# Hybrid attention, gated recurrence and FFN block with split float32 matmuls

A Trainium2 kernel in Tile, and a series of changes to it. Each change is traced through the code, then its result is given.

The kernel normalises its input, runs rotary attention and a gated recurrence, mixes the two branches and finishes with a feed-forward layer. Weights stream from HBM into three `raw` slots of `stream` and, for the units in `extra`, one more slot of the current stage pool; `nc.scalar` rounds them to a high part and `nc.vector` takes the remainder, so that the tensor engine adds high and low products in PSUM. `Block` steps multiply directly, while the `Wide` steps marked 7 also multiply sums of blocks; `sums_before` prepares some of the weight sums in DRAM with accumulating DMAs. Evacuations, attention heads and the recurrence are Python generators that the lanes and several queues interleave with the matmul steps. Tiles of one tag share a fixed number of slots, and tracked reads and writes of each tile order the engines.

## The inputs

The reference program's inputs, by name, type and shape:

~~~text
x: float32 [1, 256, 2048]
w_in: float32 [1, 2048, 17408]
w_attn_branch: float32 [1, 1024, 2048]
w_hgrn_branch: float32 [1, 1024, 2048]
w_mix_out: float32 [1, 2048, 2048]
hgrn_lower_bounds: float32 [2, 1024]
hgrn_norm_gain: float32 [1, 1024]
norm_mix_pre: float32 [1, 2048]
norm_mix_post: float32 [1, 2048]
w_ffn_gate_up: float32 [1, 2048, 11264]
w_ffn_down: float32 [1, 5632, 2048]
norm_ffn_pre: float32 [1, 2048]
norm_ffn_post: float32 [1, 2048]
~~~

## The kernel

This version passes the check below. Parts that the changes do not touch are left out, as marked.

~~~python
from collections import deque
from contextlib import ExitStack
import numpy as np
import concourse.bacc as bacc
import concourse.bass as bass
import concourse.tile as tile
from concourse import mybir
from concourse._compat import with_exitstack
from concourse.bass_utils import run_bass_kernel_spmd
from concourse.masks import make_identity
F32 = mybir.dt.float32
F32R = mybir.dt.float32r
I32 = mybir.dt.int32
AF = mybir.ActivationFunctionType
OP = mybir.AluOpType
P = 128
S = 256
D = 2048
KD = D // P
FF = 5632
KF = FF // P
HD = 128
HW = 1024
EPS = 1e-6
QSCALE = HD ** -0.5
LEVELS = (1, 2, 4, 8, 16, 32)
COL_Q, COL_K, COL_V = 0, 3072, 6144
COL_QR, COL_FR, COL_IR, COL_GR = 9216, 10240, 11264, 12288
COL_GA, COL_GB = 13312, 15360
X7, H7 = tuple(range(5)), tuple(range(5))
MIX = [[(3, 0), (4, 0), (5, 0), (0, 1), (6, 0), (1, 1), (2, 0), (7, 0)],
       [(3, 0), (4, 0), (0, 1), (5, 0), (1, 1), (2, 0), (6, 0), (7, 0)]]
def order(steps):
    k = steps.count("7")
    return [(steps[:i].count(x) + k * (x == "8"), int(x == "7")) for i, x in enumerate(steps)]
EARLY = [order(x) for x in ["88878878", "87878787"] + ["87877877"] * 6 + ["88787787", "88787878"]]
FFN = [order(x) for x in ["88878787"] + ["87877877", "87877877", "87877877", "87877877", "87877877", "87877877", "87877877", "87877877", "87877877"]]
DOWN = [[((n + 16 * j) % 22, n in by7) for n in range(KF // 2)] for j, by7 in enumerate( ([4, 6, 8, 10, 12, 14, 16, 18], [0, 2, 4, 6, 8, 10, 12, 14, 16, 18]))]
TURN = 1
PAIRS = ((0, 0), (0, 1)), ((1, 0), (1, 1)), ("p1", "p6"), ("p5", "p7")
N_RAW, N_SPLIT, AHEAD, WARM, BRIDGE, LATER = 3, 3, 2, 8, 6, 16
BY_HAND = (2, 2)
N_F = 13
BESIDE, LAG = (2, 3, 4, 5, 6, 7), 22
WIDE_FQ, FLIP = 2, 1
KEPT_P, KEPT, KEPT_H = (18,), (6, 10), (16,)
READY, PACE, READY_IN, READY_TWICE = {(2, 1), (2, 3), (3, 1), (3, 3), (4, 1), (4, 3), (5, 1), (5, 3), (6, 1), (6, 3), (7, 1), (7, 3), (8, 1), (8, 3), (9, 1), (9, 3), (10, 1), (10, 3), (11, 6), (11, 10), (11, 14), (12, 4), (12, 8), (12, 12), (12, 16)}, (4, 6), ((-5, 0), (2, 110)), ((2, 64),)
class Block:
    def __init__(self, kind, w, nk, col, xs, evac, pre=None, mid=None, post=None):
        self.kind, self.w, self.nk, self.col = kind, w, nk, col
        self.xs, self.evac = xs, evac
        self.pre, self.mid, self.post = pre, mid, post
        self.per = 4 if kind == "W" else 2
        self.width = 1024 // self.per
        self.steps = nk // self.per
        self.banks, self.at, self.side = None, {}, None
class Wide:
    def __init__(self, w, cols, order, xs, seven, evac, prep=None, pre=None, post=None, turn=None):
        self.w, self.cols, self.order, self.xs, self.seven = w, cols, order, xs, seven
        self.evac, self.prep, self.pre, self.post, self.turn = evac, prep, pre, post, turn
        self.last7 = max((i for i, (m, s) in enumerate(order) if s), default=None)
        self.steps = len(order)
        self.bank, self.open, self.rest, self.flip, self.at = {}, set(), None, False, {}
        self.whole = True
class Step:
    def __init__(self, block, i, unit, half):
        self.block, self.i, self.unit, self.half = block, i, unit, half
        self.raw = self.parts = None
# ... lines 69 to 71 left out
def tile_hybrid_block(ctx: ExitStack, tc: tile.TileContext, t, out):
    nc = tc.nc
    PSUM = bass.MemoryType.PSUM
    cpool = ctx.enter_context(tc.tile_pool(name="cpool", bufs=1, reuse_waits="tile"))
    stream = ctx.enter_context(tc.tile_pool(name="stream", bufs=1, reuse_waits="tile"))
    rpool = ctx.enter_context(tc.tile_pool(name="rpool", bufs=1, reuse_waits="tile"))
    hpool = ctx.enter_context(tc.tile_pool(name="hpool", bufs=1, reuse_waits="tile"))
    dram = ctx.enter_context(tc.tile_pool(name="dram", bufs=1, space=bass.MemoryType.DRAM))
    ctx.enter_context(tc.manual_schedule())
    serial = [0]
    def nm(s):
        serial[0] += 1
        return f"{s}_{serial[0]}"
    def rslot(s):
        return rpool.tile([P, 1024], F32R, tag="r", bufs=16, name=nm(s))
    def hslot(s):
        return hpool.tile([P, 2, 512], F32, tag="h", bufs=4, name=nm(s))
    psum = {n: ctx.enter_context(ExitStack()) for n in ("acc", "aux")}
    banks_of = {}
    def banks(n, by):
        if banks_of.get(n, (None, None))[0] != by:
            psum[n].close()
            p = tc.tile_pool(
# ... lines 95 to 99 left out
    def bank_of(n):
        return banks(n, 1).tile([P, 512], F32, tag=n, name=nm(n))
    def pair_of(n):
        return banks(n, 2).tile([P, 2, 512], F32, tag=n, name=nm(n))
    def aux():
        return bank_of("aux")
    def acc_bank():
        return bank_of("acc")
    def p3(s, dtype, n, bufs, tag=None):
        return pool["now"].tile([P, n], dtype, tag=tag or s, bufs=bufs, name=nm(s))
    def four_e():
        return p3("e", F32, 2048, 1).rearrange("p (n c) -> p n c", n=4)
    def small(s, n=8, bufs=6):
        return cpool.tile([P, n], F32, tag=f"small{n}", bufs=bufs, name=nm(s))
    def mm(ps, lhsT, rhs, start, stop):
        nc.tensor.matmul(ps, lhsT, rhs, start=start, stop=stop, skip_group_check=True)
    def rsqrt_mean(dst, ss, n, bias=None):
        w = ss.shape[-1]
        v, y, a = (small(s)[:, :w] for s in ("v", "y", "a"))
# ... lines 119 to 122 left out
        if w == 1:
            nc.vector.scalar_tensor_tensor(out=a, in0=y, scalar=v, in1=y, op0=OP.mult, op1=OP.mult)
        else:
            nc.vector.tensor_mul(a, y, y)
            nc.vector.tensor_mul(a, a, v)
        nc.vector.scalar_tensor_tensor(
            out=dst, in0=a, scalar=1.5, in1=y, op0=OP.add, op1=OP.mult
        )
    stage = ctx.enter_context(ExitStack())
    pool = {}
    def enter(name):
        if name == "late":
            stage.pop_all().close()
        elif pool:
            pool["stack"].close()
        pool["stack"] = stage.enter_context(ExitStack())
        pool["now"] = pool["stack"].enter_context(
            tc.tile_pool(name=name, bufs=1, reuse_waits="tile")
        )
        pool["name"] = name
    kp = stage.enter_context(tc.tile_pool(name="kp", bufs=1, reuse_waits="tile"))
    enter("early")
    warm = kp.tile([P, 512], mybir.dt.bfloat16, name="warm")
    nc.vector.memset(warm, 0.0)
    ones = cpool.tile([P, P], F32R, name="ones")
    ident = cpool.tile([P, P], F32, name="ident")
    make_identity(nc, ident)
    nc.gpsimd.tensor_scalar(ones, ident, 0.0, 1.0, op0=OP.mult, op1=OP.add)
    eps = cpool.tile([P, 2], F32, name="eps")
    nc.gpsimd.memset(eps[:, 0:1], EPS)
    nc.gpsimd.memset(eps[:, 1:2], -0.5 * EPS)
    rowg = pool["now"].tile([48, P], F32, name="rowg")
    nc.scalar.dma_start(rowg[0:16], t["norm_mix_pre"][0].rearrange("(a p) -> a p", p=P))
    nc.scalar.preload_act_table_set("natural_log_exp_and_others")
    colg = cpool.tile([P, 56], F32, name="colg")
    r1c = cpool.tile([P, 2], F32, name="r1c")
    rzc = cpool.tile([P, 2], F32, name="rzc")
    r2c = cpool.tile([P, 2], F32, name="r2c")
    r3c = cpool.tile([P, 2], F32, name="r3c")
    def fslot(s):
        return pool["now"].tile([P, 1024], F32, tag="f", bufs=N_F, name=nm(s))
    def kslot(s):
        return kp.tile([P, 1024], F32, tag="qk", bufs=3, name=nm(s))
    def ptile(s):
        n = {"early": 4, "middle": 5, "late": 2}[pool["name"]]
        return pool["now"].tile([P, 512], F32, tag="p", bufs=n, name=nm(s))
    rowb = kp.tile([P, S], F32, name="rowb")
    cs = kp.tile([P, 2, S], F32, name="cs")
    gainr = kp.tile([P, HW], F32, name="gainr")
    tabs = kp.tile([P, 4, S], F32, name="tabs")
    bounds = kp.tile([P, 64], F32, name="bounds")
    lb, lb1 = bounds[:, :8], bounds[:, 8:16]
    masks = {}
    blocks, seq, units, extra = [], [], [], []
    def add(*args, **kw):
        b = Block(*args, **kw)
        b.unit0 = len(units)
        blocks.append(b)
        for c in range(b.steps):
            if c % 2 == 0:
                units.append([])
            seq.append(Step(b, c, len(units) - 1, c % 2))
            units[-1].append(seq[-1])
    def add_seven(*args, flip, whole=True, stage=None, **kw):
        b = Wide(*args, **kw)
        b.flip, b.whole, b.unit0, b.stage = flip, whole, len(units), stage
        b.plus = stage == "ffn"
        blocks.append(b)
        for i in range(b.steps):
            seq.append(Step(b, i, len(units), 0))
            units.append([seq[-1]])
    def add_wide(w, nk, col, xs, ev):
        for i in range(2):
            add("W", w, nk, col + 256 * i, xs, both_halves(ev, i))
    def both_halves(ev, i):
        def go(banks):
            s = ptile("sum").rearrange("p (h t) -> p h t", h=2)
            for n, ps in enumerate(banks):
                nc.scalar.activation(s[:, n, :], ps[:, S:], AF.Copy)
            for n, ps in enumerate(banks):
                nc.vector.tensor_add(s[:, n, :], ps[:, :S], s[:, n, :])
            yield from ev(i, s)
        return go
    def parts(st):
        return (slice(0, 512), slice(512, 1024)) if st is seq[0] else (slice(0, 1024),)
    def load(u, half):
        if u >= len(units) or half >= len(units[u]):
            return
        st = units[u][half]
        b, i = st.block, st.i
        if half == 0:
            raw = raw_slot(u)
            for x in units[u]:
                x.raw = raw
        if type(b) is Wide:
            m, by7 = b.order[i]
            for g, col in enumerate(b.cols):
                src = b.w[2 * m * P : (2 * m + 2) * P, col : col + 512]
                nc.sync.dma_start(
                    raw[:, g * 1024 : (g + 1) * 1024].rearrange("p (k c) -> p k c", k=2),
                    src.rearrange("(k p) c -> p k c", p=P),
                )
                if g == 0 and by7:
                    rows = b.w[(2 * m + 1) * P : (2 * m + 2) * P, col : col + 512]
                    nc.gpsimd.dma_start(raw[:, :512], rows, accum_op=OP.add)
            return
        st.raw = st.raw[:, half * 1024 : (half + 1) * 1024]
        rows = b.per * P
        src = b.w[i * rows : (i + 1) * rows, b.col : b.col + b.width]
        src = src.rearrange("(k p) c -> p k c", p=P)
        dst = st.raw.rearrange("p (k c) -> p k c", k=b.per)
        n = len(parts(st))
        for x in range(n):
            ks = slice(x * b.per // n, (x + 1) * b.per // n)
            nc.sync.dma_start(dst[:, ks, :], src[:, ks, :])
    def raw_slot(u):
        if any(u in x for x in extra):
            return p3("raw", F32, 2048, 1)
        return stream.tile([P, 2048], F32, tag="raw", bufs=N_RAW, name=nm("raw"))
# ... lines 242 to 254 left out
    def wslot():
        return stream.tile([P, 2048], F32R, tag="w", bufs=N_SPLIT, name=nm("w"))
    def sums_home():
        return [p3(x, F32R, 1536, 1)[:, :1024] for x in ("dh", "dl")]
    def wlow():
        return p3("wl", F32R, 2048, 3)
    def split(st, only=None):
        if type(st.block) is Wide:
            flush([split_wide(st)])
            return
        raw = st.raw
        if st.parts is None:
            w = (st.home or wslot)()
            st.parts = w if type(w) is list else (w[:, :1024], w[:, 1024:])
        wh, wl = st.parts
        for n, k in enumerate(parts(st)):
            if only in (None, n):
                nc.scalar.activation(wh[:, k], raw[:, k], AF.Copy)
                nc.vector.tensor_sub(wl[:, k], raw[:, k], wh[:, k].bitcast(F32))
    def multiply(st, sides=(0, 1)):
        b, c = st.block, st.i
        wh, wl = (w.rearrange("p (k c) -> p k c", k=b.per) for w in st.parts)
        if b.banks is None:
            if b.side:
                pair = pair_of(b.side)
                b.banks = [pair[:, n, :] for n in range(2)]
            else:
                b.banks = [acc_bank() for _ in range(2)]
        for s in sides:
            if s == 1 and c == 0 and b.mid:
                b.mid()
            for kk in range(b.per):
                k = b.per * c + kk
                first, last = k == 0, k == b.nk - 1
                xh, xl, both = b.xs(k)
                if b.kind == "N":
                    ps = b.banks[s]
                    sh, sl = (x[:, s * P : (s + 1) * P] for x in (xh, xl))
                    mm(ps, sh, wh[:, kk, :], first, False)
                    mm(ps, sh, wl[:, kk, :], False, False)
                    mm(ps, sl, wh[:, kk, :], False, last)
                    continue
                h, l = (w[:, kk, s * P : (s + 1) * P] for w in (wh, wl))
                pair = [(b.banks[s], h, both), (b.banks[s][:, :S], l, xh)]
                for i, (ps, x, y) in enumerate(pair if k % 2 == 0 else pair[::-1]):
                    mm(ps, x, y, first and i == 0, last and i == 1)
    def split_wide(st):
        b, raw = st.block, st.raw
        m, by7 = b.order[st.i]
        prep = b.prep(m, by7) if b.prep else iter(())
        next(prep, None)
        hi, lo = wslot(), wlow()
        st.parts = hi, lo
        nc.scalar.activation(hi, raw, AF.Copy)
        yield
        next(prep, None)
        if by7:
            if st.sums is None:
                add_weights(st)
            st.rest = split_sums(st, st.sums, prep)
        yield
        nc.vector.tensor_sub(lo, raw, hi.bitcast(F32))
    def add_weights(st):
        w = st.raw.rearrange("p (n c) -> p n c", n=4)
        st.sums = sums_slot(st)
        d = st.sums.rearrange("p (n c) -> p n c", n=3)
        if st.block.plus:
            nc.vector.tensor_add(d[:, 0], w[:, 0], w[:, 2])
            nc.vector.tensor_sub(d[:, 1], d[:, 0], w[:, 1])
# ... lines 324 to 339 left out
    def get_ready(st):
        st.sums = sums_slot(st)
        nc.sync.dma_start(st.sums, st.ready)
# ... lines 343 to 347 left out
    def sums_before(steps):
        def one(st):
            b = st.block
            m = b.order[st.i][0]
            t00, t01, t10, t11 = (
                b.w[(2 * m + k) * P : (2 * m + k + 1) * P, c : c + 512] for k in range(2) for c in b.cols
            )
            st.ready = dram.tile([P, 1536], F32, name=nm("ready"))
            mid, row, all4 = (st.ready[:, n * 512 : (n + 1) * 512] for n in range(3))
            for dst, src in (row, t00), (mid, t10), (all4, t11):
                nc.gpsimd.dma_start(dst, src)
            for dst, src in (row, t01), (mid, row), (all4, mid):
                for _ in range(PACE[0]):
                    yield
                nc.gpsimd.dma_start(dst, src, accum_op=OP.add)
        going = []
        while steps or going:
            if steps and (len(going) < 1 or all(g[1] >= PACE[1] for g in going)):
                going.append([one(steps.pop(0)), 0])
            for g in list(going):
                g[1] += 1
                if next(g[0], "end") == "end":
                    going.remove(g)
            yield
    def multiply_wide(st, sides=(0, 1), groups=(0, 1)):
        b, i = st.block, st.i
        m, by7 = b.order[i]
        def prod(key, x, w, j, last=False):
            if key not in b.bank:
                side = "aux" if b.flip == (type(key) is not tuple) else "acc"
# ... lines 378 to 389 left out
        def act_of(s, k):
            return [x[:, s * P : (s + 1) * P] for x in b.xs(2 * m + k)[:2]]
# ... lines 392 to 457 left out
    def pair_sums(x, which, store, slot):
        for m in which:
            f = ptile("f").rearrange("p (k t) -> p k t", k=2)
            xs = x.slots[m]
            nc.vector.tensor_add(f, xs[:, :, 0, :].bitcast(F32), xs[:, :, 1, :].bitcast(F32))
            dst = slot().rearrange("p (z n t) -> p z n t", z=2, n=4)
            yield from seven_sums(f, dst)
            store[m] = sums_of(dst)
            yield
    def sums_of(dst):
        return lambda n: (dst[:, 0, n, :], dst[:, 1, n, :])
    class Split:
        def __init__(self, s, nk, slot=rslot):
            self.flat, self.slots, self.there = [], [], set()
            for _ in range(nk // 2 if slot else 0):
                self.grow(slot(s))
        def grow(self, x):
            self.flat.append(x)
            self.slots.append(x.rearrange("p (k z t) -> p k z t", k=2, z=2))
# ... lines 477 to 480 left out
        def f32(self, k):
            return self(k)[0].bitcast(F32)
        def put(self, n, src, timed=False):
            self.high(n, src, timed)
            self.low(n, src, timed)
        def high(self, n, src, timed=False):
            hi = self.slots[n][:, :, 0, :]
            if timed:
                hi, src = by_side(hi), in_time(src)
            nc.scalar.activation(hi, src, AF.Copy)
        def low(self, n, src, timed=False):
            hi, lo = (self.slots[n][:, :, z, :] for z in range(2))
            if timed:
# ... lines 494 to 496 left out
        def after(self, q):
# ... lines 498 to 501 left out
            return x
        def turned(self, src, n0, n):
            for i in range(n):
                ps = aux()
                for kk in range(2):
                    for b in range(2):
                        at = kk * S + b * P
                        c = (2 * i + kk) * P
                        nc.tensor.transpose(ps[:, at : at + P], src[:, b, c : c + P], ident)
                yield
                self.put(n0 + i, ps.rearrange("p (k t) -> p k t", k=2))
    def transpose_in(src, gcol, dst, c, apart=False):
        ps = []
        for k in (2 * c, 2 * c + 1):
# ... lines 516 to 524 left out
        def high(kk):
            k = 2 * c + kk
            nc.scalar.activation(dst(k)[0], ps[kk], AF.Copy, scale=gcol[:, k : k + 1])
# ... lines 528 to 546 left out
    def by_side(x):
        return x.rearrange("p n (two j) -> p n two j", two=2)
    def in_time(x):
        return x.rearrange("p n (j two) -> p n two j", two=2)
    def by_rows(row, n):
        return row[:, None, :].to_broadcast([P, n, S])
    evacs, turns, lanes, work, done = deque(), deque(), [deque(), deque()], deque(), []
# ... lines 554 to 561 left out
    def advance_lanes():
        for lane in lanes:
            if not lane and work:
                lane.append(work.popleft())
            advance(lane)
    def flush(q):
        q = deque(q) if type(q) is list else q
        while q:
            advance(q)
# ... lines 571 to 574 left out
    def load_x(j, lo=0, hi=512):
        nc.sync.dma_start(xt[j][:, :, lo:hi], xv[:, :, j * 512 + lo : j * 512 + hi])
    def sumsq(dst, pieces, first=0):
        for j, x in enumerate(pieces, first):
            for b in range(2):
# ... lines 580 to 631 left out
    def start():
        keep_warm(WARM)
        ps = aux()
        nc.tensor.transpose(ps[:, :16], rowg[:16], ident[:16, :16])
        nc.vector.tensor_copy(colg[:, :16], ps[:, :16])
        high, low = transpose_in(xt, colg, xT, 0, True)
        for kk in range(2):
            high(kk)
            low(kk)
            split(seq[0], kk)
        keep_warm(BRIDGE - 1)
        split(seq[1])
        lanes[0].append(opening())
# ... lines 645 to 651 left out
    def keep(key, width):
        kept[key] = dram.tile([S, width], F32, name=nm("kept"))
        return kept[key].rearrange("(p b) c -> p b c", b=2)
    def back(dst, key, lo, hi, timed=False):
        x = kept[key]
        x = x.rearrange("(b p) c -> p b c", b=2) if timed else x.rearrange("(p b) c -> p b c", b=2)
        nc.gpsimd.dma_start(dst, x[:, :, lo:hi])
    def evac_kept(key, fn):
        def go(b):
            dst = keep(key, 1024)
            add_up(b)
            yield
            for s in range(2):
                e = b.rest[:, 2 * s : 2 * s + 2].rearrange("p g c -> p (g c)")
                nc.scalar.activation(e, e, fn, scale=r1c[:, s : s + 1])
                nc.sync.dma_start(dst[:, s, :], e)
                yield
        return go
    def waiting(n, lane):
        for _ in range(n):
            yield
        yield from lane
    def end_early():
        flush(evacs)
        nc.scalar.preload_act_table_set("natural_log_exp_and_others")
        enter("middle")
        attnT.append(Split("attnT", 8))
        recT.append(Split("recT", 8, None))
        for half in range(2):
            gN[half] = hslot("g")
            back(gN[half], ("g", half), 0, 512, True)
            iN[half] = hslot("v")
            back(iN[half], "i", 512 * half, 512 * half + 512, True)
        for key, shape in (("lmask", [P, len(LEVELS), 64]), ("amask", [P, 2, 512])):
            masks[key] = pool["now"].tile(shape, F32, name=key)
            nc.gpsimd.dma_start(masks[key], t[key])
        for half in range(WIDE_FQ):
            lanes[half].append(waiting((2, LAG)[half], recurrence(half)))
        start_attention(0)()
    def values_back(half):
        for g in range(3):
            vN[half, g] = hslot("v") if half == 0 and g < 2 else nslot("v")
            back(vN[half, g], ("v", g), 512 * half, 512 * half + 512)
    def gate_back(key, j):
        gates[key, j] = nslot("gate") if (key, j) not in IN_R else sided(rslot("gate"))
        back(gates[key, j], (key, j // 2), j % 2 * 512, j % 2 * 512 + 512)
    fT, qT, gN, iN = {}, {}, {}, {}
    def evac_f(half):
        def ev(i, src):
            while "lb" not in ready:
                yield
            if i == 0:
                fT[half] = fslot("f").rearrange("p (h t) -> p h t", h=4)
            dst = fT[half]
            d = dst[:, 2 * i : 2 * i + 2, :]
            nc.vector.tensor_mul(in_time(d), by_side(src), by_side(by_rows(rowb, 2)))
            yield
            nc.scalar.activation(d, d, AF.Sigmoid)
            yield
            for h in (2 * i, 2 * i + 1):
                g = 4 * half + h
                nc.vector.tensor_scalar(
                    dst[:, h, :], dst[:, h, :], lb1[:, g : g + 1], lb[:, g : g + 1],
                    op0=OP.mult, op1=OP.add,
                )
        return ev
    def evac_fq(half):
        def go(b):
            add_up(b)
            yield
            e = b.rest
            for s in range(2):
                r, sig = r1c[:, s : s + 1], ptile("sig")
                nc.scalar.activation(sig, e[:, 2 * s + 1], AF.Sigmoid, scale=r)
                nc.scalar.activation(e[:, 2 * s], e[:, 2 * s], AF.Sigmoid, scale=r)
                nc.vector.scalar_tensor_tensor(
                    out=e[:, 2 * s + 1], in0=e[:, 2 * s + 1], scalar=r, in1=sig,
                    op0=OP.mult, op1=OP.mult,
                )
                yield
            for g in range(2):
                turns.append([turn_fq(half, g, e)])
        return go
    def turn_fq(half, g, e):
        def go(b):
            side = "aux" if b.flip else "acc"
            pair = pair_of(side) if b.whole else [bank_of(side) for _ in range(2)]
            dst = (fT, qT)[g][half] = rslot("fq").bitcast(F32).rearrange("p (h t) -> p h t", h=4)
            pss = [pair[:, i, :] if b.whole else pair[i] for i in range(2)]
            for i, ps in enumerate(pss):
                for kk in range(2):
                    for s in range(2):
                        at, c = kk * S + s * P, (2 * i + kk) * P
                        nc.tensor.transpose(ps[:, at : at + P], e[:, 2 * s + g, c : c + P], ident)
            for i, ps in enumerate(pss):
                ps = ps.rearrange("p (k t) -> p k t", k=2)
                if g:
                    nc.scalar.activation(in_time(dst[:, 2 * i : 2 * i + 2, :]), by_side(ps), AF.Copy)
                    continue
                for kk in range(2):
                    h = 4 * half + 2 * i + kk
                    nc.scalar.activation(
                        in_time(dst[:, 2 * i + kk : 2 * i + kk + 1, :]), by_side(ps[:, kk : kk + 1, :]),
                        AF.Identity, scale=lb1[:, h : h + 1], bias=lb[:, h : h + 1],
                    )
        return go
    def evac_qr(half, then=None):
        def ev(i, src):
            if i == 0:
                qT[half] = fslot("q").rearrange("p (h t) -> p h t", h=4)
            d = qT[half][:, 2 * i : 2 * i + 2, :]
            s = ptile("sig").rearrange("p (h t) -> p h t", h=2)
            nc.vector.tensor_mul(in_time(d), by_side(src), by_side(by_rows(rowb, 2)))
            yield
            nc.scalar.activation(s, d, AF.Sigmoid)
            yield
            nc.vector.tensor_mul(d, d, s)
            if i == 1 and then:
                then()
        return ev
    def evac_g(half):
        def go(banks):
            while "r1c" not in ready:
                yield
            dst, there = hslot("g"), keep(("g", half), 512)
            s = [ptile("sig") for _ in banks]
            for i, ps in enumerate(banks):
                nc.scalar.activation(s[i], ps, AF.Sigmoid, scale=r1c[:, i : i + 1])
                nc.scalar.activation(dst[:, i, :], ps, AF.Copy, scale=r1c[:, i : i + 1])
            for _ in range(1 if half == 0 else 5):
                yield
            for i in range(2):
                nc.vector.tensor_mul(dst[:, i, :], dst[:, i, :], s[i])
                nc.vector.tensor_mul(
                    dst[:, i, :], dst[:, i, :], gainr[:, half * 512 : (half + 1) * 512]
                )
                nc.gpsimd.dma_start(there[:, i, :], dst[:, i, :])
                yield
        return go
    IN_R = (("a", 2), ("a", 3))
    def sided(x):
        return x.bitcast(F32).rearrange("p (b c) -> p b c", b=2)
    def nslot(s):
        return sided(fslot(s))
    qkT, vN = {}, {}
    def evac_rope(key, o, tab, then=None):
        cos = tabs[:, tab, :]
        sin = tabs[:, tab + 1, :]
        def ev(i, src):
            if o == 0:
                slot = kslot if key[0] in (0, 3) else fslot
                qkT[key] = slot("qk").rearrange("p (h t) -> p h t", h=4)
            yield
            w = ptile("w").rearrange("p (h t) -> p h t", h=2)
            for m, n in ((0, 64), (64, 0)):
                nc.vector.tensor_mul(
                    w[m : m + 64], src[n : n + 64],
                    sin[n : n + 64, None, :].to_broadcast([64, 2, S]),
                )
                if m == 0:
                    yield
            yield
            nc.vector.tensor_mul(src, src, by_rows(cos, 2))
            nc.vector.tensor_add(qkT[key][:, o : o + 2, :], src, w)
            if then:
                then()
        return ev
    attnT, recT, heads_in = [], [], {}
    def attention(pair, hh):
        head = 2 * pair + hh
        yield
        while (head // 4, 2) not in vN:
            yield
        for par in range(2):
            own = slice(par * P, (par + 1) * P)
            ps = aux()
            for g in range(3):
                q, k = qkT[pair, g][:, hh, own], qkT[pair, g][:, 2 + hh, :]
                if g == 0:
                    mm(ps[:, :S], q, k, True, True)
                else:
                    mm(ps[:, P * (g + 1) : P * (g + 2)], q, k[:, own], True, True)
            yield
            p = ptile("p")
            m = small("m")
            nc.vector.tensor_tensor_reduce(
                out=p, in0=ps, in1=masks["amask"][:, par, :], scale=1.0, scalar=3e38,
                op0=OP.add, op1=OP.min, accum_out=m[:, 0:1],
            )
            nc.scalar.activation(p, p, AF.Exp, scale=-1.0, bias=m[:, 0:1], accum_out=m[:, 1:2])
            nc.vector.reciprocal(m[:, 2:3], m[:, 1:2])
            nc.vector.tensor_scalar(p, p, m[:, 2:3], None, op0=OP.mult)
            yield
            yield
            ps = aux()
            for c in range(4):
                cols = slice(c * P, (c + 1) * P)
                nc.tensor.transpose(ps[:, cols], p[:, cols], ident)
            yield
            pt = ptile("pt")
            nc.scalar.activation(pt, ps, AF.Copy)
            yield
            if pair not in heads_in:
                heads_in[pair] = aux()
            o = heads_in[pair][:, hh * S : (hh + 1) * S]
            for c in range(4):
                v = vN[head // 4, max(c - 1, 0)][:, c if c < 2 else par]
                v = v[:, head % 4 * P : (head % 4 + 1) * P]
                mm(o[:, own], v, pt[:, c * P : (c + 1) * P], c == 0, c == 3)
            yield
        hi, lo, _ = attnT[0](head)
        nc.scalar.activation(hi, o, AF.Copy)
        nc.vector.tensor_sub(lo, o, attnT[0].f32(head))
        done.append(head)
        yield
    def recurrence(half):
        q, f, g = qT[half], fT[half], gN[half]
        q = q.rearrange("p h t -> p (h t)")
        f = f.rearrange("p h t -> p (h t)")
        def spans(x, w):
            return x.rearrange("p (n w) -> p n w", w=w)
        kk, tot, at = fslot("kk"), fslot("tot"), fslot("at")
        nc.gpsimd.memset(at, 0.0)
        nc.vector.tensor_scalar(kk, f, -1.0, 1.0, op0=OP.mult, op1=OP.add)
        yield
        behind = []
# ... lines 878 to 888 left out
            def go():
                yield
                nc.scalar.activation(hi, x, AF.Copy)
                yield
                nc.vector.tensor_sub(lo, x, hi.bitcast(F32))
                yield
                yield
                banks = [aux() for _ in range(n // 512)]
                for i, ps in enumerate(banks):
                    for j, y in enumerate((hi, lo)):
                        mm(ps, ones, y[:, i * 512 : (i + 1) * 512], j == 0, j == 1)
                for ps, there in zip(banks, place):
                    yield
                    there(ps)
# ... lines 903 to 1042 left out
    def evac_rec_branch(j):
        def go(banks):
            part[j] = hslot("part")
            for i in range(2):
                nc.vector.tensor_mul(part[j][:, i, :], banks[i], gates["r", j][:, i, :])
                yield
        return go
    def evac_attn_branch(j):
        def go(banks):
            if not yT:
                yT.append(Split("yT", KD))
            y, g = part[j], gates["a", j]
            for i in range(2):
                nc.vector.tensor_mul(g[:, i, :], banks[i], g[:, i, :])
            yield
            for i in range(2):
                nc.vector.tensor_add(y[:, i, :], y[:, i, :], g[:, i, :])
            yield
            turns.append(yT[0].turned(y, 2 * j, 2))
# ... lines 1062 to 1068 left out
    def begin_late():
        flush(lanes[1])
        enter("late")
# ... lines 1072 to 1094 left out
    def mix_sum(j, i, b):
        e = b.rest[:, 2 * i + j % 2]
        nc.vector.tensor_add(e, b.bank[i, j % 2], e)
    def mix_square(j, i, b):
        sq = zss[0][:, 4 * i + j : 4 * i + j + 1]
        nc.scalar.activation(ptile("junk"), b.rest[:, 2 * i + j % 2], AF.Square, accum_out=sq)
# ... lines 1101 to 1115 left out
    def norm_of_mix(i, base):
        sq = zss[0][:, 4 * i + 3 : 4 * i + 4]
        rsqrt_mean(rzc[:, i : i + 1], sq, D, base)
    def residual(j, lo=0, hi=512, sides=(0, 1), spread=True):
        if j not in h_t:
            h_t[j] = hslot("h")
        h = h_t[j]
        for i in sides:
# ... lines 1124 to 1127 left out
            else:
                nc.vector.scalar_tensor_tensor(
                    out=h[:, i, lo:hi], in0=z, scalar=r, in1=x, op0=OP.mult, op1=OP.add
                )
    def residual_of(m, sides=(0, 1), spread=True):
        residual(m // 2, m % 2 * 256, m % 2 * 256 + 256, sides, spread)
    def turn_side(c, i):
# ... lines 1135 to 1233 left out
    def second_norm():
# ... lines 1235 to 1247 left out
        if len(H7) > 4:
            for n in range(len(H7) - 2):
                kept["h", n] = dram.tile([P, 1024], F32, name=nm("kept"))
# ... lines 1251 to 1268 left out
    def turn_act(u, b):
# ... lines 1270 to 1275 left out
        return lambda: turn_into(dst, pair, u, b.whole)
    def turn_into(dst, pair, u, whole):
        for i in range(2):
            ps = pair[:, i, :] if whole else pair[i]
# ... lines 1280 to 1287 left out
        if whole:
            nc.scalar.activation(dst, pair.rearrange("p i (k t) -> p (i k) t", k=2), AF.Copy)
    def evac_first_gate(banks):
        e = gate_t[0] = four_e()
        src = banks
# ... lines 1293 to 1299 left out
        for i in range(2):
            nc.scalar.activation(e[:, 2 * i], src[i], AF.Silu, scale=r2c[:, i : i + 1])
            yield
    def evac_first_up(banks):
        e = gate_t[0]
        for i in range(2):
# ... lines 1306 to 1350 left out
    def act(k):
        return parts_of[k // 2](k % 2)
    def down_sum(j, i, b):
        f = b.rest[:, 2 * i + j % 2]
        nc.vector.tensor_add(f, b.bank[i, j % 2], f)
# ... lines 1356 to 1384 left out
    def finish(i, j):
# ... lines 1386 to 1393 left out
        def store(j, lo=0, hi=512, eng=nc.sync):
            z = fz[j][:, i, lo:hi]
            nc.vector.scalar_tensor_tensor(
                out=z, in0=z, scalar=r3, in1=h_t[j][:, i, lo:hi], op0=OP.mult, op1=OP.add
            )
            eng.dma_start(ov[:, i, j * 512 + lo : j * 512 + hi], z)
# ... lines 1400 to 1405 left out
    w_in = t["w_in"][0]
    def start_recurrence(half):
        return lambda: lanes[0].append(recurrence(half))
    def start_attention(pair):
        def go():
            work.extend(attention(pair, h) for h in range(2))
        return go
    def heads(k):
        while k not in done:
            advance_lanes()
        return attnT[0](k)
    for half in range(2):
        add("N", w_in, KD, COL_GR + 512 * half, xT, evac_g(half),
            mid=(lambda: transpose_in(xt, colg, xT, 1)) if half == 0 else None,
            post=more_x if half == 0 else None)
    def rope_block(pair, g, o):
        col, tab = (COL_K, 2) if o else (COL_Q, 0)
        then = start_attention(pair) if pair and o and g == 2 else None
        add("W", w_in, KD, col + 1024 * g + 256 * pair, xT,
            both_halves(evac_rope((pair, g), o, tab, then), 0))
    def rest_of_sums():
        flush(lanes[1])
        lanes[1].append(pair_sums(xT, X7[4:], x7, lambda: rslot("so")))
    ropes = [(pair, g, o) for pair in range(4) for g in range(3) for o in (0, 2)]
    early = [(COL_GA, ("a", 0), AF.Sigmoid), (COL_GB, ("r", 0), AF.Sigmoid),
             (COL_GA + 1024, ("a", 1), AF.Sigmoid), (COL_GB + 1024, ("r", 1), AF.Sigmoid)]
    early += [(COL_V, ("v", 0), AF.Copy), (COL_V + 1024, ("v", 1), AF.Copy), (COL_IR, "i", AF.Copy)]
    early += list(range(WIDE_FQ)) + [(COL_V + 2048, ("v", 2), AF.Copy)]
    flip = False
    for n, what in enumerate(early):
        if type(what) is int:
            cols, evac = (COL_FR + 512 * what, COL_QR + 512 * what), evac_fq(what)
        else:
            cols, evac = (what[0], what[0] + 512), evac_kept(*what[1:])
        add_seven(w_in, cols, EARLY[n], xT, lambda m: x7[m],
                  evac, flip=flip, whole=n < len(early) - 1, turn=1 if n else 6,
                  pre=({0: lambda: advance(evacs), 1: rest_of_sums}).get(n))
        if n in BESIDE:
            rope_block(*ropes.pop(0))
            blocks[-1].side = "aux" if flip else "acc"
        else:
            flip = not flip
# ... lines 1448 to 1469 left out
    w = w_gu = t["w_ffn_gate_up"][0]
    add("N", w, KD, 0, lambda k: hT[0](k), evac_first_gate,
        post=more_h)
    add("N", w, KD, FF, lambda k: hT[0](k), evac_first_up)
    for j in range(1, 11):
        add_seven(w, (512 * j, FF + 512 * j), FFN[j - 1], lambda k: hT[0](k),
                  lambda m: h7[m], evac_ffn, stage="ffn", flip=j % 2 == 0, turn=1 if j == 1 else TURN,
                  pre=(lambda: (flush(evacs), flush(lanes[1]))) if j == 1 else None)
    for j in range(2):
        add_seven(t["w_ffn_down"][0], (1024 * j, 1024 * j + 512), DOWN[j], act,
                  lambda m: a7[m], evac_down, stage="down", prep=prep_act, flip=j == 1, whole=j == 0,
                  pre=begin_down if j == 0 else None, turn=3 if j == 0 else None)
    blocks[-2].at[4] = lambda: nc.scalar.preload_act_table_set("natural_log_exp_and_others")
    for n, st in enumerate(seq):
        st.n = n
    for j, b in enumerate(blocks[mix_last + 3 :], 1):
        b.plus = any(k == j for k, _ in READY)
    ready_in, ready_twice = (
        {blocks[first_w].unit0 + u for r in x for u in range(*r)} for x in (READY_IN, READY_TWICE)
    )
    beside = [b for b in blocks if type(b) is Block and b.side]
    ready_in |= {st.unit for st in seq if st.block in beside[:-1]}
    before = sums_before([
        st for st in seq if type(st.block) is Wide and (blocks.index(st.block) - mix_last - 2, st.i) in READY
    ])
    wide = [st.unit for st in seq if type(st.block) is Wide]
    extra.append(range(wide[0] + N_RAW, blocks[first_w].unit0, N_RAW + 1))
    first = blocks[mix_last + 3].unit0 + N_RAW + 1
    extra.append(range(first, len(units) + N_RAW + 1, N_RAW + 1))
    if len(H7) > 4:
        first_j = [b for b in blocks if b.w is w_gu and type(b) is Wide][0]
        first_j.at[4] = more_sums
        blocks[-1].at[6] = h_back
    later = []
    def ahead(n):
        sums = seq[n + 1].rest if n + 1 < len(seq) else None
        close = sums and seq[n].rest
        if sums and not close:
            next(sums)
        if n + AHEAD < len(seq):
            st = seq[n + AHEAD]
            parts = split_wide(st) if type(st.block) is Wide else iter(())
            next(parts, None)
            if type(seq[n].block) is Block and seq[n].block.side and type(st.block) is Wide and st.i == 0:
# ... lines 1514 to 1523 left out
        else:
            split(st)
        def rest():
            next(parts, None)
            load_behind(st)
        if close:
            later.append(sums)
        return rest
    load_x(0, 0, 256)
    load(0, 0)
    load_x(0, 256, 512)
    load(0, 1)
    for j in range(1, 4):
        load_x(j)
        load(j, 0)
        if j < 3:
            load(j, 1)
    start()
    load(3, 1)
    for n, st in enumerate(seq):
        b, i = st.block, st.i
        if n == mix_end:
            from_mix_to_ffn(n)
        if mix_end <= n < mix_end + 5:
            continue
        if i in b.at:
            b.at[i]()
        if i == 0 and b.pre:
            b.pre()
        if n >= 2:
            rest = ahead(n)
            late = type(b) is Wide and i == b.last7 == b.steps - 1
            if not late:
                rest()
        if n >= len(seq) - 3:
            continue
        if type(b) is Wide:
            if i == b.turn and b.order[i][1]:
                st.between = lambda: turn_act(turns.popleft(), b) if turns else None
            multiply_wide(st)
# ... lines 1564 to 1610 left out
_INS = [
# ... lines 1612 to 1636 left out
def kernel(**inputs):
# ... lines 1638 to 1644 left out
    for name, a in arrays.items():
        args[name] = nc.dram_tensor(
            f"in_{name}", a.shape, mybir.dt.from_np(a.dtype), kind="ExternalInput"
        ).ap()
    out = nc.dram_tensor("out_0_dram", (1, S, D), F32, kind="ExternalOutput").ap()
# ... lines 1650 to 1654 left out
~~~

## The check

Each version is built for the chip and then run in the instruction-level simulator with its race detector on. The run must end, and the outputs must be finite and agree with the reference within bounds. A version can fail by a data race (a PSUM bank conflict among them), a semaphore race, a deadlock, NaN or inf, wrong values, a read of memory that it has not written, or a refusal by the build. The simulator fills memory that was never written with NaN and refuses most reads of bytes that still belong to an earlier tile. Tile gives a tile its slot at its first write; tiles of one tag take their slots in the order in which the code first writes them, while other ready work may be reordered; a deadlock over slots is found when the kernel is built.

## Change 1, to the kernel above

~~~diff
--- before.py
+++ after.py
@@ -673,7 +673,6 @@
         yield from lane
     def end_early():
         flush(evacs)
-        nc.scalar.preload_act_table_set("natural_log_exp_and_others")
         enter("middle")
         attnT.append(Split("attnT", 8))
         recT.append(Split("recT", 8, None))
@@ -1487,8 +1486,7 @@
     ready_in, ready_twice = (
         {blocks[first_w].unit0 + u for r in x for u in range(*r)} for x in (READY_IN, READY_TWICE)
     )
-    beside = [b for b in blocks if type(b) is Block and b.side]
-    ready_in |= {st.unit for st in seq if st.block in beside[:-1]}
+    ready_in |= {st.unit for st in seq if type(st.block) is Block and st.block.side}
     before = sums_before([
         st for st in seq if type(st.block) is Wide and (blocks.index(st.block) - mix_last - 2, st.i) in READY
     ])
~~~

The change drops the `natural_log_exp_and_others` preload at the start of `end_early` and puts the units of every block with a `side`, the last one included, into `ready_in`. Two things are to be checked: whether every activation issued after `end_early` still runs with a table set that holds its function, and whether every `st.ready` sum from `sums_before` is complete before `get_ready` reads it.

The removed line is a preload and not an activation. The printed preloads name only `natural_log_exp_and_others`, yet `evac_g` and `evac_fq` run `AF.Sigmoid` before `end_early`, and `evac_first_gate` later runs `AF.Silu`. The Trainium skill's page "ScalarE: Activation LUTs" states that a pass of the compiler back end puts a load before every activation that needs one. The first `AF.Exp` after `end_early` therefore still finds its set loaded.

`one` writes the DRAM tile `st.ready` with three copies and three `accum_op=OP.add` DMAs on `nc.gpsimd`. Each access is tracked on that tile, so an accumulate waits for the write it builds on, and `nc.sync.dma_start(st.sums, st.ready)` waits for every write that stands before it. The new line only enlarges `ready_in`: six blocks of 16 / 4 = 4 steps give 12 units where there were 10. `before` is one generator with a fixed sequence, and `ready_in` holds units at which it is advanced (the lines that do so are left out), so two more units bring its DMAs forward and put none behind a `get_ready`. They read only input weights and `st.ready` itself and take no SBUF slot, so both places hold.

Verdict: it passes the check.

Result: the version passed the check.

## Change 2, on top of change 1

~~~diff
--- before.py
+++ after.py
@@ -41,7 +41,7 @@
 N_RAW, N_SPLIT, AHEAD, WARM, BRIDGE, LATER = 3, 3, 2, 8, 6, 16
 BY_HAND = (2, 2)
 N_F = 13
-BESIDE, LAG = (2, 3, 4, 5, 6, 7), 22
+BESIDE, LAG = (1, 2, 3, 4, 5, 6), 24
 WIDE_FQ, FLIP = 2, 1
 KEPT_P, KEPT, KEPT_H = (18,), (6, 10), (16,)
 READY, PACE, READY_IN, READY_TWICE = {(2, 1), (2, 3), (3, 1), (3, 3), (4, 1), (4, 3), (5, 1), (5, 3), (6, 1), (6, 3), (7, 1), (7, 3), (8, 1), (8, 3), (9, 1), (9, 3), (10, 1), (10, 3), (11, 6), (11, 10), (11, 14), (12, 4), (12, 8), (12, 12), (12, 16)}, (4, 6), ((-5, 0), (2, 110)), ((2, 64),)
@@ -193,15 +193,10 @@
             units.append([seq[-1]])
     def add_wide(w, nk, col, xs, ev):
         for i in range(2):
-            add("W", w, nk, col + 256 * i, xs, both_halves(ev, i))
-    def both_halves(ev, i):
+            add("W", w, nk, col + 256 * i, xs, whole_bank(ev, i))
+    def whole_bank(ev, i):
         def go(banks):
-            s = ptile("sum").rearrange("p (h t) -> p h t", h=2)
-            for n, ps in enumerate(banks):
-                nc.scalar.activation(s[:, n, :], ps[:, S:], AF.Copy)
-            for n, ps in enumerate(banks):
-                nc.vector.tensor_add(s[:, n, :], ps[:, :S], s[:, n, :])
-            yield from ev(i, s)
+            yield from ev(i, banks[0].rearrange("p (h t) -> p h t", h=2))
         return go
     def parts(st):
         return (slice(0, 512), slice(512, 1024)) if st is seq[0] else (slice(0, 1024),)
@@ -277,9 +272,9 @@
         if b.banks is None:
             if b.side:
                 pair = pair_of(b.side)
-                b.banks = [pair[:, n, :] for n in range(2)]
+                b.banks = [pair[:, 0, :]]
             else:
-                b.banks = [acc_bank() for _ in range(2)]
+                b.banks = [acc_bank() for _ in range(1 if b.kind == "W" else 2)]
         for s in sides:
             if s == 1 and c == 0 and b.mid:
                 b.mid()
@@ -295,9 +290,10 @@
                     mm(ps, sl, wh[:, kk, :], False, last)
                     continue
                 h, l = (w[:, kk, s * P : (s + 1) * P] for w in (wh, wl))
-                pair = [(b.banks[s], h, both), (b.banks[s][:, :S], l, xh)]
-                for i, (ps, x, y) in enumerate(pair if k % 2 == 0 else pair[::-1]):
-                    mm(ps, x, y, first and i == 0, last and i == 1)
+                ps = b.banks[0][:, s * S : (s + 1) * S]
+                mm(ps, h, xh, first, False)
+                mm(ps, h, xl, False, False)
+                mm(ps, l, xh, False, last)
     def split_wide(st):
         b, raw = st.block, st.raw
         m, by7 = b.order[st.i]
@@ -810,8 +806,9 @@
                 if m == 0:
                     yield
             yield
-            nc.vector.tensor_mul(src, src, by_rows(cos, 2))
-            nc.vector.tensor_add(qkT[key][:, o : o + 2, :], src, w)
+            s = ptile("sum").rearrange("p (h t) -> p h t", h=2)
+            nc.vector.tensor_mul(s, src, by_rows(cos, 2))
+            nc.vector.tensor_add(qkT[key][:, o : o + 2, :], s, w)
             if then:
                 then()
         return ev
@@ -839,7 +836,7 @@
             )
             nc.scalar.activation(p, p, AF.Exp, scale=-1.0, bias=m[:, 0:1], accum_out=m[:, 1:2])
             nc.vector.reciprocal(m[:, 2:3], m[:, 1:2])
-            nc.vector.tensor_scalar(p, p, m[:, 2:3], None, op0=OP.mult)
+            nc.scalar.activation(p, p, AF.Copy, scale=m[:, 2:3])
             yield
             yield
             ps = aux()
@@ -1421,7 +1418,7 @@
         col, tab = (COL_K, 2) if o else (COL_Q, 0)
         then = start_attention(pair) if pair and o and g == 2 else None
         add("W", w_in, KD, col + 1024 * g + 256 * pair, xT,
-            both_halves(evac_rope((pair, g), o, tab, then), 0))
+            whole_bank(evac_rope((pair, g), o, tab, then), 0))
     def rest_of_sums():
         flush(lanes[1])
         lanes[1].append(pair_sums(xT, X7[4:], x7, lambda: rslot("so")))
~~~

The change accumulates both sides of each "W" block in one PSUM bank, read directly by `evac_rope`, moves softmax scaling to `nc.scalar`, and alters `BESIDE` and `LAG`. Two things are to be checked: whether side 0's partial sums in `b.banks[0]` survive side 1's `first` matmul, and whether `evac_rope` finishes reading that bank before a later tile of its tag takes it.

For a "W" block `multiply` runs `for s in sides` outside `for kk in range(b.per)`, with `b.per` 4 and `nk` 16, so a block has 4 steps of 4 values of `k`. Both sides now write `b.banks[0][:, s * S : (s + 1) * S]`: columns 0–255 and 256–511 of one 2 KiB bank, on all 128 partitions. `first` is `k == 0`, true once for each side. In step 0, side 0 adds `k` 0 to 3; then side 1 issues `mm(ps, h, xh, first, False)` with start set. By the Trainium skill's page "PSUM — Partial Sum Buffer" this clears the written bits of the whole bank on the quadrants written, and a later matmul without the flag overwrites there. Side 0 at `k` 4 overwrites its sum and ends with 12 of 16 terms.

`evac_rope` reads the bank in two sine products and in `nc.vector.tensor_mul(s, src, by_rows(cos, 2))`. The tile is released only after these, so no later tile takes the bank early. The reads are in order but fetch a damaged side 0: queries and keys of head `2 * pair` are wrong, and so is the output.

Verdict: it gives wrong values.

Result: the version gave wrong values.

~~~text
output 0 (1, 256, 2048): relative error 4.329e-02 (under 2e-2 is asked for); farthest at (0, 3, 781): -1.3400483131408691 for 2.3074967861175537
~~~

## Change 3, on top of change 1

This one passes the check and is taken as given; later changes start from it.

~~~diff
--- before.py
+++ after.py
@@ -41,7 +41,7 @@
 N_RAW, N_SPLIT, AHEAD, WARM, BRIDGE, LATER = 3, 3, 2, 8, 6, 16
 BY_HAND = (2, 2)
 N_F = 13
-BESIDE, LAG = (2, 3, 4, 5, 6, 7), 22
+BESIDE, LAG = (1, 2, 3, 4, 5, 6), 16
 WIDE_FQ, FLIP = 2, 1
 KEPT_P, KEPT, KEPT_H = (18,), (6, 10), (16,)
 READY, PACE, READY_IN, READY_TWICE = {(2, 1), (2, 3), (3, 1), (3, 3), (4, 1), (4, 3), (5, 1), (5, 3), (6, 1), (6, 3), (7, 1), (7, 3), (8, 1), (8, 3), (9, 1), (9, 3), (10, 1), (10, 3), (11, 6), (11, 10), (11, 14), (12, 4), (12, 8), (12, 12), (12, 16)}, (4, 6), ((-5, 0), (2, 110)), ((2, 64),)
~~~

## Change 4, on top of change 3

~~~diff
--- before.py
+++ after.py
@@ -33,7 +33,7 @@
 def order(steps):
     k = steps.count("7")
     return [(steps[:i].count(x) + k * (x == "8"), int(x == "7")) for i, x in enumerate(steps)]
-EARLY = [order(x) for x in ["88878878", "87878787"] + ["87877877"] * 6 + ["88787787", "88787878"]]
+EARLY = [order(x) for x in ["88878878"] + ["87877877"] * 6 + ["87878787", "88787787", "88787878"]]
 FFN = [order(x) for x in ["88878787"] + ["87877877", "87877877", "87877877", "87877877", "87877877", "87877877", "87877877", "87877877", "87877877"]]
 DOWN = [[((n + 16 * j) % 22, n in by7) for n in range(KF // 2)] for j, by7 in enumerate( ([4, 6, 8, 10, 12, 14, 16, 18], [0, 2, 4, 6, 8, 10, 12, 14, 16, 18]))]
 TURN = 1
@@ -41,7 +41,7 @@
 N_RAW, N_SPLIT, AHEAD, WARM, BRIDGE, LATER = 3, 3, 2, 8, 6, 16
 BY_HAND = (2, 2)
 N_F = 13
-BESIDE, LAG = (1, 2, 3, 4, 5, 6), 16
+BESIDE, LAG = (1, 2, 3, 4, 5, 6), 24
 WIDE_FQ, FLIP = 2, 1
 KEPT_P, KEPT, KEPT_H = (18,), (6, 10), (16,)
 READY, PACE, READY_IN, READY_TWICE = {(2, 1), (2, 3), (3, 1), (3, 3), (4, 1), (4, 3), (5, 1), (5, 3), (6, 1), (6, 3), (7, 1), (7, 3), (8, 1), (8, 3), (9, 1), (9, 3), (10, 1), (10, 3), (11, 6), (11, 10), (11, 14), (12, 4), (12, 8), (12, 12), (12, 16)}, (4, 6), ((-5, 0), (2, 110)), ((2, 64),)
@@ -193,15 +193,10 @@
             units.append([seq[-1]])
     def add_wide(w, nk, col, xs, ev):
         for i in range(2):
-            add("W", w, nk, col + 256 * i, xs, both_halves(ev, i))
-    def both_halves(ev, i):
+            add("W", w, nk, col + 256 * i, xs, whole_bank(ev, i))
+    def whole_bank(ev, i):
         def go(banks):
-            s = ptile("sum").rearrange("p (h t) -> p h t", h=2)
-            for n, ps in enumerate(banks):
-                nc.scalar.activation(s[:, n, :], ps[:, S:], AF.Copy)
-            for n, ps in enumerate(banks):
-                nc.vector.tensor_add(s[:, n, :], ps[:, :S], s[:, n, :])
-            yield from ev(i, s)
+            yield from ev(i, banks[0].rearrange("p (h t) -> p h t", h=2))
         return go
     def parts(st):
         return (slice(0, 512), slice(512, 1024)) if st is seq[0] else (slice(0, 1024),)
@@ -277,9 +272,9 @@
         if b.banks is None:
             if b.side:
                 pair = pair_of(b.side)
-                b.banks = [pair[:, n, :] for n in range(2)]
+                b.banks = [pair[:, 0, :]]
             else:
-                b.banks = [acc_bank() for _ in range(2)]
+                b.banks = [acc_bank() for _ in range(1 if b.kind == "W" else 2)]
         for s in sides:
             if s == 1 and c == 0 and b.mid:
                 b.mid()
@@ -295,9 +290,10 @@
                     mm(ps, sl, wh[:, kk, :], False, last)
                     continue
                 h, l = (w[:, kk, s * P : (s + 1) * P] for w in (wh, wl))
-                pair = [(b.banks[s], h, both), (b.banks[s][:, :S], l, xh)]
-                for i, (ps, x, y) in enumerate(pair if k % 2 == 0 else pair[::-1]):
-                    mm(ps, x, y, first and i == 0, last and i == 1)
+                ps = b.banks[0][:, s * S : (s + 1) * S]
+                mm(ps, h, xh, first, False)
+                mm(ps, h, xl, False, False)
+                mm(ps, l, xh, False, last)
     def split_wide(st):
         b, raw = st.block, st.raw
         m, by7 = b.order[st.i]
@@ -839,7 +835,7 @@
             )
             nc.scalar.activation(p, p, AF.Exp, scale=-1.0, bias=m[:, 0:1], accum_out=m[:, 1:2])
             nc.vector.reciprocal(m[:, 2:3], m[:, 1:2])
-            nc.vector.tensor_scalar(p, p, m[:, 2:3], None, op0=OP.mult)
+            nc.scalar.activation(p, p, AF.Copy, scale=m[:, 2:3])
             yield
             yield
             ps = aux()
@@ -1421,7 +1417,7 @@
         col, tab = (COL_K, 2) if o else (COL_Q, 0)
         then = start_attention(pair) if pair and o and g == 2 else None
         add("W", w_in, KD, col + 1024 * g + 256 * pair, xT,
-            both_halves(evac_rope((pair, g), o, tab, then), 0))
+            whole_bank(evac_rope((pair, g), o, tab, then), 0))
     def rest_of_sums():
         flush(lanes[1])
         lanes[1].append(pair_sums(xT, X7[4:], x7, lambda: rslot("so")))
~~~

The change reorders `EARLY`, raises `LAG` to 24, accumulates both sides of each "W" block in one PSUM bank read directly by its evacuation, and moves softmax scaling to `nc.scalar`. Two things are to be checked: whether `x7[4]` from `rest_of_sums` is stored before the second early block uses it, and whether side 0's partial sums in `b.banks[0]` survive side 1's `first` matmul.

`EARLY[1]` is now "87877877", which `order` turns into (5, 0), (0, 1), (6, 0), (1, 1), (2, 1), (7, 0), (3, 1), (4, 1). The sum for `m` 4 is first needed in step 7 of that block. `rest_of_sums` is the block's `pre`: it flushes `lanes[1]` and queues `pair_sums` for `X7[4:]`, which is 4 alone. `store[m] = sums_of(dst)` runs only after `seven_sums` is drained, and readers of `dst` wait for its writes. A lookup finds finished sums or no entry, so no partial number enters here.

`b.banks` of a "W" block holds one bank, and side `s` takes its columns from `s * S`. Step 0 issues 12 matmuls for side 0, `k` 0 to 3, and then side 1's `k` 0 with `first` true. The Trainium skill's page "PSUM — Partial Sum Buffer" gives that flag's reach as the whole 2 KiB bank on every quadrant written, here all four, so side 0's written bits go too. Its data stays until step 1, where `mm(ps, h, xh, first, False)` at `k` 4 finds clear bits and overwrites. Four of 16 terms are lost, and `evac_rope` rotates wrong queries and keys for every head `2 * pair`.

Verdict: it gives wrong values.

Result: the version gave wrong values.

~~~text
output 0 (1, 256, 2048): relative error 4.329e-02 (under 2e-2 is asked for); farthest at (0, 3, 781): -1.3400468826293945 for 2.3074967861175537
~~~
